# A change to a kernel

A Trainium2 kernel in raw Bass for eight cores. Each change is traced through the code before it is run; then its result is given, and at the end why.

## The inputs

From the reference program:

~~~python
D_MODEL = 1024
BATCH = 16
SEQ = 2048
DEPTH = 1
HEAD_DIM = 64
HEADS_PER_GROUP = 4
DILATION_GROUPS = ((128, 1), (512, 4), (2048, 16))
N_ATT_GROUPS = len(DILATION_GROUPS)
N_ATT_HEADS = N_ATT_GROUPS * HEADS_PER_GROUP
ATT_WIDTH = N_ATT_HEADS * HEAD_DIM
ATT_OUT_WIDTH = HEADS_PER_GROUP * HEAD_DIM
BLOCK = 128
POOL_WINDOWS = (2, 4, 8, 16)
N_POOL_GROUPS = len(POOL_WINDOWS)
POOL_WIDTH = D_MODEL
POOL_GROUP_WIDTH = POOL_WIDTH // N_POOL_GROUPS
IN_WIDTH = 3 * ATT_WIDTH + POOL_WIDTH + 2 * D_MODEL
D_FF = -(-8 * D_MODEL // (3 * 256)) * 256
N_ADA = 6
DEEPNORM_ALPHA = (2.0 * DEPTH) ** 0.25
DEEPNORM_BETA = (8.0 * DEPTH) ** -0.25
LN_EPS = 1e-5
kernel_name = "hybrid_dilated_attn_pool_deepnorm_adaln"
def setup_inputs(seed: int = 0) -> dict:
    key = jax.random.key(seed)
    ks = jax.random.split(key, 20)
    f32 = jnp.float32
    nrm = lambda k, shape, s: jax.random.normal(k, shape, f32) * s
    w_in = nrm(ks[3], (DEPTH, D_MODEL, IN_WIDTH), D_MODEL ** -0.5)
    w_in = w_in.at[:, :, 2 * ATT_WIDTH:3 * ATT_WIDTH].multiply(DEEPNORM_BETA)
    return {
        "x": nrm(ks[0], (BATCH, SEQ, D_MODEL), 1.0),
        "c": nrm(ks[1], (BATCH, D_MODEL), 1.0),
        "w_ada": nrm(ks[2], (DEPTH, D_MODEL, N_ADA * D_MODEL), 0.5 * D_MODEL ** -0.5),
        "b_ada": nrm(ks[4], (DEPTH, N_ADA * D_MODEL), 0.02),
        "w_in": w_in,
        "w_branch_att": nrm(ks[5], (DEPTH, ATT_OUT_WIDTH, D_MODEL), ATT_OUT_WIDTH ** -0.5),
        "w_pool_group": nrm(ks[6], (DEPTH, N_POOL_GROUPS, POOL_GROUP_WIDTH, POOL_GROUP_WIDTH), POOL_GROUP_WIDTH ** -0.5),
        "pool_scale": 1.0 + nrm(ks[7], (DEPTH, POOL_WIDTH), 0.1),
        "w_branch_pool": nrm(ks[8], (DEPTH, POOL_WIDTH, D_MODEL), POOL_WIDTH ** -0.5),
        "w_out": nrm(ks[9], (DEPTH, D_MODEL, D_MODEL), DEEPNORM_BETA * D_MODEL ** -0.5),
        "ln1_g": 1.0 + nrm(ks[10], (DEPTH, D_MODEL), 0.02),
        "ln1_b": nrm(ks[11], (DEPTH, D_MODEL), 0.02),
        "w_gate": nrm(ks[12], (DEPTH, D_MODEL, D_FF), D_MODEL ** -0.5),
        "w_up": nrm(ks[13], (DEPTH, D_MODEL, D_FF), D_MODEL ** -0.5),
        "w_down": nrm(ks[14], (DEPTH, D_FF, D_MODEL), DEEPNORM_BETA * D_FF ** -0.5),
        "ln2_g": 1.0 + nrm(ks[15], (DEPTH, D_MODEL), 0.02),
        "ln2_b": nrm(ks[16], (DEPTH, D_MODEL), 0.02),
    }
~~~

## The kernel

This version passes the check below. Parts that the changes do not touch are left out, as marked.

~~~python
import contextlib
import math
import numpy as np
import concourse.bass as bass
import concourse.mybir as mybir
from concourse.ap import AP
from concourse.bass_utils import run_bass_kernel_spmd
F32 = mybir.dt.float32
BF16 = mybir.dt.bfloat16
ALU = mybir.AluOpType
AF = mybir.ActivationFunctionType
P = 128
D = 1024
KC = 8
S = 2048
HALF = 1024
# ... lines 17 to 25 left out
NW = 6
# ... lines 27 to 38 left out
def const_tables():
# ... lines 40 to 44 left out
    bias = np.empty((128, 12, 256), np.float32)
# ... lines 46 to 67 left out
class Reg:
    __slots__ = ("w", "r")
    def __init__(self):
        self.w = None
        self.r = {}
# ... lines 73 to 78 left out
class Arena:
# ... lines 80 to 85 left out
    def R(self, off, n):
        return self.regs[off // self.gran:(off + n - 1) // self.gran + 1]
    def A(self, off, dims, p0=0, np_=P):
        return AP(self.tensor, p0 * self.pitch + off, [[self.pitch, np_]] + [list(d) for d in dims])
class K:
# ... lines 91 to 94 left out
        self.act = Eng(nc.scalar, self.sem("tl_act"))
        self.dve = Eng(nc.vector, self.sem("tl_dve"))
# ... lines 97 to 100 left out
    def sem(self, name):
        return self.es.enter_context(self.nc.semaphore(name))
    def sb(self, name, shape, dt):
        return self.es.enter_context(self.nc.sbuf_tensor(name, shape, dt))
# ... lines 105 to 131 left out
    def op(self, e, fn, reads=(), writes=()):
        if self.dry:
            return
        self._waits(e, reads, writes)
        e.tl.cnt += 1
        fn().then_inc(e.tl.sem, 1)
        self._record(e.tl, e.tl.cnt, reads, writes)
    def group(self, fns, reads=(), writes=(), inc=True):
        if self.dry:
            return
        e = self.pe
        self._waits(e, reads, writes)
        for fn in fns:
            ins = fn()
        tick = e.tl.cnt + 1
        if inc:
            ins.then_inc(e.tl.sem, 1)
            e.tl.cnt = tick
        self._record(e.tl, tick, reads, writes)
    def dma(self, q, tl, xfers, reads=(), writes=()):
# ... lines 152 to 164 left out
def build_program():
# ... lines 166 to 191 left out
    with contextlib.ExitStack() as es:
        k = K(nc, es)
        PE, ACT, DVE, POOL, SP = k.pe, k.act, k.dve, k.pool, k.sp
        bias_t = k.sb("bias_t", [P, 12, 256], F32)
        bands_t = k.sb("bands_t", [P, 12, 128], BF16)
        corr_t = k.sb("corr_t", [P, 4, 16], F32)
        onesm = k.sb("onesm", [P, P], BF16)
        ones_t = k.sb("ones_t", [P, 64], BF16)
        cT_t = k.sb("cT_t", [P, KC, NB], F32)
        scT_t = k.sb("scT_t", [P, KC, NB], BF16)
        badaT_t = k.sb("badaT_t", [P, 48], F32)
        modT = k.sb("modT", [P, 48, NB], F32)
        prm = k.sb("prm", [P, 5, KC], F32)
        A1 = k.sb("A1", [P, KC, NB], F32)
        A2 = k.sb("A2", [P, KC, NB], F32)
        G2 = k.sb("G2", [P, KC, NB], F32)
        B2 = k.sb("B2", [P, KC, NB], F32)
        GA = k.sb("GA", [P, 2, KC, NB], F32)
        eps_t = k.sb("eps_t", [P, 1], F32)
        watt = k.sb("watt", [P, 2, D], BF16)
        hT = k.sb("hT", [P, KC, S], BF16)
        attT = k.sb("attT", [P, 2, S], BF16)
        wring = k.sb("wring", [P, NW, KC * 256], BF16)
        T1 = k.sb("T1", [P, 8192], F32)
        T2 = k.sb("T2", [P, 8192], BF16)
# ... lines 217 to 222 stand in the diff
        st_t = k.sb("st_t", [P, 5, 512], F32)
        psum = [es.enter_context(nc.psum_tensor(f"ps{i}", [P, 512], F32)) for i in range(8)]
        ps_reg = [Reg() for _ in range(8)]
        ps_held = [False] * 8
        ps_next = [0]
        def new_bank(hold=False):
            for _ in range(16):
                i = ps_next[0]
                ps_next[0] = (i + 1) % 8
                if not ps_held[i]:
                    ps_held[i] = hold
                    return i
            raise RuntimeError("no psum bank")
        def ps_ap(bk, off, dims):
            b_ = psum[bk][:]
            return AP(b_.tensor, b_.offset + off, [[512, P]] + [list(d) for d in dims])
        aT1 = Arena(T1, 8192, 512)
        aT2 = Arena(T2, 8192, 512)
# ... lines 241 to 246 stand in the diff
        T3f_pitch = T3f.ap[0][0]
        sgp = sg_t[:].ap[0][0]
        def t4b(off, dims):
            return AP(T4b.tensor, T4b.offset + off, [[T4b_pitch, P]] + [list(d) for d in dims])
        def actT_ap(fl, off, n):
            return t4b(fl * 1024 + off, [[1, n]])
        def actT_regs(fl, off, n=512):
            return aT4.R((fl * 1024 + off) // 2, n // 2)
        def sg_ap(off, n, p0=0, np_=P):
            return AP(sg_t[:].tensor, sg_t[:].offset + p0 * sgp + off, [[sgp, np_], [1, n]])
        r_hT = [[Reg() for _ in range(4)] for _ in range(KC)]
        r_attT = [[Reg() for _ in range(4)] for _ in range(2)]
        r_w = [Reg() for _ in range(NW)]
        r_const = Reg()
        r_c0 = Reg()
        r_sc = Reg()
        r_mp = [Reg() for _ in range(4)]
        r_ones = Reg()
        r_xg = Reg()
        r_m2 = Reg()
        r_sg = [Reg() for _ in range(4)]
        r_t12 = [Reg() for _ in range(4)]
        r_ybs = [Reg() for _ in range(6)]
        r_st = [Reg() for _ in range(5)]
        r_watt = Reg()
        r_bands = Reg()
# ... lines 273 to 285 left out
        def pump():
            if k.dry:
                return
            while ring["free"] and ring["emitted"] < len(plan):
                j = ring["emitted"]
                s = ring["free"].pop(0)
                fn, rds = plan[j]
# ... lines 293 to 297 left out
        def wload(fn, rds=()):
# ... lines 299 to 312 left out
        def wv(slot, kk, c0, n):
            if slot >= NW:
                return hT[:, slot - NW, kk * 256 + c0: kk * 256 + c0 + n]
            return wring[:, slot, kk * 256 + c0: kk * 256 + c0 + n]
# ... lines 317 to 320 left out
        def mm_group(bank, cols, pairs, reads, inc=True):
            n = len(pairs)
            fns = [lambda lhsT=lhsT, rhs=rhs, i=i: nc.tensor.matmul(
# ... lines 324 to 326 left out
        def run(units, bg=None, per=1):
            for u in units:
                u()
                for _ in range(per):
                    if bg:
                        bg.pop(0)()
# ... lines 333 to 351 left out
        def mod_unit(it):
            rm = r_mp[it % 4] if it < 8 else r_m2
            sl = wload(wfull(w_ada[it]), [r_xg] if it == 8 else ())
            bk = new_bank()
            fns = []
# ... lines 357 to 363 left out
            j0 = 2 * it
# ... lines 365 to 380 left out
        def s0_first():
# ... lines 382 to 389 left out
            def load(tt, after):
                rds = [] if k.dry else [ring["landed"][after]]
                src = xT[0].rearrange("(k p) t -> p k t", p=P)[:, :, tt * 512:(tt + 1) * 512]
# ... lines 393 to 401 left out
            def mod(tt, m):
                src, regs = stage(tt, m)
# ... lines 404 to 447 left out
        def qk_units(ph, eng=None):
# ... lines 449 to 451 left out
            units = []
            for tt in range(4):
                for mc in range(2):
                    def u(mc=mc, tt=tt):
                        if mc == 0 and tt == 0:
                            st["s"] = wload(wfull(w_qk[ph]), [r_xg] if ph == 1 else ())
                        sl = st["s"]
                        bk = new_bank()
                        mm_group(bk, (0, 512), [(wv(sl, kk, mc * 128, 128), hT[:, kk, tt * 512:(tt + 1) * 512]) for kk in range(KC)],
                                 reads=[r_w[sl]] + [r_hT[kk][tt] for kk in range(KC)])
                        o = base + mc * 2048
                        if g == 0:
                            src, dst = psum[bk][:, :], aT2.A(o + 512 * tt, [[1, 512]])
                            regs = aT2.R(o + 512 * tt, 512)
                        elif g == 1:
                            src, dst = ps_ap(bk, 0, [[1, 4], [4, 128]]), aT2.A(o + 128 * tt, [[512, 4], [1, 128]])
                            regs = aT2.R(o, 2048)
                        else:
                            src, dst = ps_ap(bk, 0, [[1, 16], [16, 32]]), aT2.A(o + 32 * tt, [[128, 16], [1, 32]])
                            regs = aT2.R(o, 2048)
                        copy_evac(eng or k.evac_eng(), dst, src, 0.125 if mc == 0 else None, [ps_reg[bk]], regs)
                        if mc == 1 and tt == 3:
                            wfree(sl)
                    units.append(u)
            return units
        def v_units(g, eng=None):
            st = {}
            units = []
            for pr in range(8):
                def u(pr=pr):
                    if pr == 0:
                        st["s"] = wload(wfull(w_v[g]))
                    sv = st["s"]
                    gb = 2 * pr
                    bk = new_bank()
                    for j in range(2):
                        ts = tok_slice(g, gb + j)
                        tts = sorted(set([ts.start // 512, (ts.stop - 1) // 512])) if g == 0 else range(4)
                        mm_group(bk, (j * 256, j * 256 + 256), [(hT[:, kk, ts], wv(sv, kk, 0, 256)) for kk in range(KC)],
                                 reads=[r_w[sv]] + [r_hT[kk][t_] for kk in range(KC) for t_ in tts], inc=(j == 1))
                    copy_evac(eng or k.evac_eng(), aT3.A(gb * 256, [[1, 512]]), psum[bk][:, :], None, [ps_reg[bk]], aT3.R(gb * 256, 512))
                    if pr == 7:
                        wfree(sv)
                units.append(u)
            return units
        def pt_ap(sidx, rel, dims):
            if sidx < 8:
                return aT3.A(4096 + sidx * 512 + rel, dims)
            return t4b(4096 + (sidx - 8) * 512 + rel, dims)
        def pt_regs(sidx):
            if sidx < 8:
                return aT3.R(4096 + sidx * 512, 512)
            return aT4.R(2048 + (sidx - 8) * 256, 256)
        def att_parts(ph):
# ... lines 506 to 509 left out
            qkr = aT2.R(qo, 4096)
            def scores(pr):
                gb2 = 2 * pr
                ws = [256 if ((gb2 + j) % nb) < nb - 1 else 128 for j in range(2)]
                sbk = [new_bank(), new_bank()]
                fns = []
                for j in range(2):
                    gb = gb2 + j
                    for e_ in range(2):
                        kT = aT2.A(ko + gb * 128, [[1, 128]], p0=64 * e_, np_=64)
                        qT = aT2.A(qo + gb * 128, [[1, ws[j]]], p0=64 * e_, np_=64)
# ... lines 521 to 544 stand in the diff
                fns, rds = [], [r_ones]
                def acc(e_, col, lh, rh, first, final):
                    fns.append(lambda: nc.tensor.matmul(psum[ob][64 * e_:64 * e_ + 64, col:col + 128], lh, rh, start=first, stop=final))
                for j in range(2):
                    gb = gb2 + j
                    keys = [(gb, pr, j * 256)]
                    if gb % nb > 0:
                        keys.insert(0, (gb - 1, pr - 1, 384) if j == 0 else (gb - 1, pr, 128))
                    for (kb, kp, rel) in keys:
                        rds += aT3.R(kb * 256, 256) + pt_regs(kp % NPT) + pt_regs(NPT + kp % NPT)
                    for den in range(2):
                        for i, (kb, kp, rel) in enumerate(keys):
                            for e_ in range(2):
                                lh = ones_t[:] if den else aT3.A(kb * 256 + (2 * hp + e_) * 64, [[1, 64]])
                                acc(e_, den * 256 + j * 128, lh, pt_ap(NPT * e_ + kp % NPT, rel, [[1, 128]]), i == 0, i == len(keys) - 1)
                k.group(fns, reads=rds, writes=[ps_reg[ob]])
                src = ps_ap(ob, 0, [[256, 2], [1, 256]])
                o = 2 * hp * 2048
                if g == 0:
                    dst = aT1.A(o + 128 * gb2, [[2048, 2], [1, 256]])
                    aregs = aT1.R(o + 128 * gb2, 256) + aT1.R(o + 2048 + 128 * gb2, 256)
                    copy_evac(ACT if pr % 2 == 0 else DVE, dst, src, None, [ps_reg[ob]], aregs)
                    return
                if g == 1:
                    t0 = 512 * (gb2 % 4) + gb2 // 4
                    dst = aT1.A(o + t0, [[2048, 2], [4, 256]])
                    aregs = aT1.R(o + t0, 1024) + aT1.R(o + 2048 + t0, 1024)
                else:
                    src = ps_ap(ob, 0, [[256, 2], [128, 2], [1, 128]])
# ... lines 574 to 590 left out
        def att_all(fills):
            parts = [att_parts(ph) for ph in range(6)]
            vnext = {ph: v_units(ph // 2 + 1, ACT) for ph in (1, 3)}
            for t in range(26):
                fill = list(fills[t])
# ... lines 596 to 606 left out
                    ph, sp = divmod(t, 4)
                    for pr in (2 * sp, 2 * sp + 1):
                        post += parts[ph][0](pr)
                n = max(len(fill), 1)
                for i in range(max(n, len(post))):
                    if i < len(post):
                        post[i]()
                    if i < len(fill):
                        fill[i]()
        def p1_proj_units(pg_, hf):
# ... lines 617 to 623 stand in the diff
                def u(gi=gi, grp=grp):
                    if gi == 0:
                        st["s"] = wload(wfull(w_pi[pg_]))
                    sp_ = st["s"]
                    bk = new_bank()
                    for j, tau in enumerate(grp):
                        tk0 = t0 + 128 * (tau - 1)
                        mm_group(bk, (j * 256, j * 256 + 256),
                                 [(hT[:, kk, tk0:tk0 + 128], wv(sp_, kk, 0, 256)) for kk in range(KC)],
# ... lines 633 to 638 stand in the diff
            return units
        def p1_band_units(pg_, hf):
            wpool = POOL_W[pg_]
            ui = pg_ % 2
            units = []
            for cc in range(2):
                for tq in range(2):
                    def u(cc=cc, tq=tq):
                        pc = 2 * pg_ + cc
# ... lines 648 to 655 stand in the diff
                            opening = hf == 0 and tau == 1
# ... lines 657 to 663 stand in the diff
                            k.op(DVE, lambda: nc.vector.tensor_tensor(
                                aT2.A(pc * 1024, [[1, 16]]), psum[bk][:, 0:16], corr_t[:, pg_, :], ALU.mult),
                                reads=[ps_reg[bk], r_const], writes=regs)
                    units.append(u)
            return units
        def p1_units(hf):
            pr_ = [p1_proj_units(g, hf) for g in range(4)]
            bd = [p1_band_units(g, hf) for g in range(4)]
            return pr_[0] + pr_[1] + bd[0] + pr_[2] + bd[1] + pr_[3] + bd[2] + bd[3]
        def fold_units():
            ybp = ybs_t[:].ap[0][0]
            def wpg_ap(ec, g, c0):
                return AP(ybs_t[:].tensor, ybs_t[:].offset + ec * 1024 + g * 256 + c0, [[ybp, P], [1, 128]])
            def fetch():
                k.dma(SP, tl_pg, [(sg_ap(0, 2048), w_pgT.rearrange("p a g c -> p (a g c)"))], writes=r_sg)
            def prep():
                for ec in range(2):
                    for g in range(4):
                        o = ec * 1024 + g * 256
                        k.op(DVE, lambda o=o, g=g, ec=ec: nc.vector.tensor_scalar(
                            AP(ybs_t[:].tensor, ybs_t[:].offset + o, [[ybp, P], [1, 256]]), sg_ap(o, 256),
                            prm[:, 4, 2 * g + ec:2 * g + ec + 1], None, ALU.mult),
                            reads=r_sg + [r_const], writes=r_ybs)
            units = [fetch, prep]
            st = {}
            for m2 in range(4):
                for q in range(4):
                    def u(m2=m2, q=q):
                        if q == 0:
                            st["s"] = wload(wfull(w_bp[m2]))
                        sl = st["s"]
                        bk = new_bank()
                        for j in range(2):
                            kk = 2 * q + j
                            g, cc = kk // 2, kk % 2
                            mm_group(bk, (j * 256, j * 256 + 256),
                                     [(wpg_ap(ec, g, cc * 128), wv(sl, 2 * g + ec, 0, 256)) for ec in range(2)],
                                     reads=[r_w[sl]] + r_ybs, inc=(j == 1))
                        stg = u_t[:, m2 % 2, 0:8, :]
                        copy_evac(ACT, stg[:, 2 * q:2 * q + 2, :], psum[bk][:, :].rearrange("p (a c) -> p a c", c=256), None,
                                  [ps_reg[bk]], [aU[m2 % 2]])
                        if q == 3:
                            wfree(sl)
                            k.dma(SP, tl_f[m2 % 2], [(wfold[m2], stg)], reads=[aU[m2 % 2]], writes=[r_fold[m2]])
# ... lines 708 to 710 left out
        stat = {}
        def stats_feed(key, m, c0, w):
            yoff = m * 1024 + c0
            yreg = aT1.R(yoff, w)
            ysrc = aT1.A(yoff, [[1, w]])
            i0 = 2 * (feed["n"] % 3)
            feed["n"] += 1
            k.op(ACT, lambda: nc.scalar.copy(ybs_t[:, i0, 0:w], ysrc), reads=yreg, writes=[r_ybs[i0]])
            k.op(ACT, lambda: nc.scalar.activation(ybs_t[:, i0 + 1, 0:w], ysrc, AF.Square), reads=yreg, writes=[r_ybs[i0 + 1]])
            feed["q"].append((key, m, i0, w))
            while len(feed["q"]) > 2:
                stats_pe()
        def stats_pe():
            key, m, i0, w = feed["q"].pop(0)
            if m == 0:
                stat[key] = (new_bank(hold=True), new_bank(hold=True))
            for j in range(2):
                bk = stat[key][j]
                k.group([lambda bk=bk, j=j: nc.tensor.matmul(psum[bk][:, 0:w], onesm[:], ybs_t[:, i0 + j, 0:w], start=(m == 0), stop=(m == KC - 1))],
                        reads=[r_ybs[i0 + j], r_ones], writes=[ps_reg[bk]])
        def stats_flush():
            while feed["q"]:
                stats_pe()
        def ln_moments(key, si, w=512):
            bm, bq = stat[key]
            s1 = 2 + 2 * si
            k.op(ACT, lambda: nc.scalar.copy(st_t[:, s1, 0:w], psum[bm][:, 0:w]), reads=[ps_reg[bm]], writes=[r_st[s1]])
            k.op(ACT, lambda: nc.scalar.activation(st_t[:, 0, 0:w], psum[bm][:, 0:w], AF.Square), reads=[ps_reg[bm]], writes=[r_st[0]])
        def ln_rstd(key, si, w=512):
            bm, bq = stat[key]
            s0 = 1 + 2 * si
            k.op(DVE, lambda: nc.vector.tensor_tensor(st_t[:, 0, 0:w], psum[bq][:, 0:w], st_t[:, 0, 0:w], ALU.subtract),
                 reads=[ps_reg[bq], r_st[0]], writes=[r_st[0]])
            k.op(ACT, lambda: nc.scalar.activation(st_t[:, 0, 0:w], st_t[:, 0, 0:w], AF.Ln, bias=eps_t[:, 0:1]),
                 reads=[r_st[0], r_ones], writes=[r_st[0]])
# ... lines 746 to 751 stand in the diff
            k.op(DVE, lambda: nc.vector.tensor_tensor(yap, yap, st_t[:, 2 + 2 * si, 0:w], ALU.subtract),
                 reads=yreg + [r_st[2 + 2 * si]], writes=yreg)
        def ln_scale(m, c0, w, si):
            yoff = m * 1024 + c0
            yap, yreg = aT1.A(yoff, [[1, w]]), aT1.R(yoff, w)
            k.op(DVE, lambda: nc.vector.tensor_tensor(yap, yap, st_t[:, 1 + 2 * si, 0:w], ALU.mult),
                 reads=yreg + [r_st[1 + 2 * si]], writes=yreg)
        def ln1_chunk(b, m, tt):
            ln_scale(m, tt * 512, 512, tt)
            yoff = m * 1024 + tt * 512
            k.op(ACT, lambda: nc.scalar.activation(
                h2ap(m, tt), aT1.A(yoff, [[1, 512]]), AF.Identity, bias=sc(B2, m, b), scale=sc(G2, m, b)),
                reads=aT1.R(yoff, 512) + [r_m2], writes=h2regs(m, tt))
        def ln1_steps(b, tt):
            cen = [lambda m=m: ln_center(m, tt * 512, 512, tt) for m in range(KC)]
            fin = [lambda m=m: ln1_chunk(b, m, tt) for m in range(KC)]
            out = [cen[0]]
            for m in range(KC):
                if m + 1 < KC:
                    out.append(cen[m + 1])
                out.append(fin[m])
            return out
        def x1_chunks(tt):
            def mk(m):
                def f():
                    yoff = m * 1024 + tt * 512
                    yap, yreg = aT1.A(yoff, [[1, 512]]), aT1.R(yoff, 512)
                    k.op(ACT, lambda: nc.scalar.activation(yap, yap, AF.Identity, bias=prm[:, 1, m:m + 1], scale=prm[:, 0, m:m + 1]),
                         reads=yreg + [r_const], writes=yreg)
                return f
# ... lines 782 to 788 stand in the diff
                     reads=yreg + [r_const], writes=yreg)
                oi = oix[0]
# ... lines 791 to 798 stand in the diff
        def d1_units(b, hf):
            t0 = hf * HALF
            st = {}
            units = []
            for m in range(KC):
                for tt in range(2):
                    def u(m=m, tt=tt):
                        m2, mi = m // 2, m % 2
                        if mi == 0 and tt == 0:
                            st["a"] = wload(wfull(w_ga[m2]))
# ... lines 809 to 811 left out
                        tk = slice(t0 + tt * 512, t0 + tt * 512 + 512)
                        hrd = [r_hT[kk][2 * hf + tt] for kk in range(KC)]
                        b_ga = new_bank()
                        mm_group(b_ga, (0, 512), [(wv(sga, kk, mi * 128, 128), hT[:, kk, tk]) for kk in range(KC)], reads=[r_w[sga]] + hrd)
                        b_gb = new_bank()
                        mm_group(b_gb, (0, 512), [(wv(sgb, kk, mi * 128, 128), hT[:, kk, tk]) for kk in range(KC)], reads=[r_w[sgb]] + hrd)
                        b_a = new_bank()
                        mm_group(b_a, (0, 512), [(watt[:, kc, m * 128:(m + 1) * 128], attT[:, kc, tk]) for kc in range(2)],
                                 reads=[r_watt] + [r_attT[kc][2 * hf + tt] for kc in range(2)])
                        b_b = new_bank()
                        mm_group(b_b, (0, 512), [(wv(sbp, kk, mi * 128, 128), aT2.A(kk * 1024 + tt * 512, [[1, 512]])) for kk in range(KC)],
                                 reads=[r_w[sbp]] + [r_ for kk in range(KC) for r_ in aT2.R(kk * 1024 + tt * 512, 512)])
# ... lines 824 to 826 left out
                        si = 2 * (tt % 2)
# ... lines 828 to 841 left out
        def x_loads(b, hf):
            t0 = hf * HALF
            for m in range(KC):
                k.dma(SP, tl_y[m], [(aT1.A(m * 1024, [[1, HALF]]), xT[b, m * P:(m + 1) * P, t0:t0 + HALF])], writes=aT1.R(m * 1024, 1024))
        def y_step(bk, gsel, m, b, c0, w=512):
            yoff = m * 1024 + c0
# ... lines 848 to 854 left out
                def u():
                    if tt == 0 and m % 2 == 0:
                        st[m // 2] = wload(wfull(w_out[m // 2]))
                    so, mi = st[m // 2], m % 2
                    bk = new_bank()
                    mm_group(bk, (0, 512), [(wv(so, kk, mi * 128, 128), aT3.A(kk * 1024 + tt * 512, [[1, 512]])) for kk in range(KC)],
                             reads=[r_w[so]] + [r_ for kk in range(KC) for r_ in aT3.R(kk * 1024 + tt * 512, 512)])
                    if tt == 1 and mi == 1:
                        wfree(so)
                    y_step(bk, 0, m, b, tt * 512)
                    stats_feed((b, 1, tt), m, tt * 512, 512)
                return u
            return [[mk(tt, m) for m in range(KC)] for tt in range(2)]
        def f1_unit(b, f0, fl, tt, st):
            def u():
                c = fl // 2
                if ("g", c) not in st:
                    st["g", c] = wload(wfull(w_gate[(f0 + fl) // 2]))
                    st["u", c] = wload(wfull(w_up[(f0 + fl) // 2]))
                sgt, sup = st["g", c], st["u", c]
                fo = ((f0 + fl) % 2) * 128
                h2r = [r_ for kk in range(KC) for r_ in h2regs(kk, tt)]
                bg = new_bank()
                mm_group(bg, (0, 512), [(wv(sgt, kk, fo, 128), h2ap(kk, tt)) for kk in range(KC)], reads=rw(sgt) + h2r)
                bu = new_bank()
                mm_group(bu, (0, 512), [(wv(sup, kk, fo, 128), h2ap(kk, tt)) for kk in range(KC)], reads=rw(sup) + h2r)
                f1_close(fl, tt, st, bg, bu)
            return u
        def f1_close(fl, tt, st, bg, bu):
# ... lines 884 to 889 left out
            si = six[0]
# ... lines 891 to 893 left out
        def h2ap(kk, tt):
            return aT2.A(kk * 1024 + tt * 512, [[1, 512]])
        def h2regs(kk, tt):
            return aT2.R(kk * 1024 + tt * 512, 512)
        def f2_unit(b, nf, m, c0, slots, free, w=512):
            def u():
                sd, mi = slots[m // 2], m % 2
                bk = new_bank()
                mm_group(bk, (0, w), [(wv(sd, kf, mi * 128, 128), actT_ap(kf, c0, w)) for kf in range(nf)],
                         reads=[r_w[sd]] + [r_ for kf in range(nf) for r_ in actT_regs(kf, c0, w)])
                if free:
                    wfree(sd)
                y_step(bk, 1, m, b, c0, w)
# ... lines 907 to 910 left out
        def f1_block(b, f0, fls, tt, st, pre):
            banks, slots = [], []
            for fl in fls:
                c = fl // 2
                if ("g", c) not in st:
                    st["g", c] = wload(wfull(w_gate[(f0 + fl) // 2]))
                    st["u", c] = wload(wfull(w_up[(f0 + fl) // 2]))
                for nm in ("g", "u"):
                    banks.append(new_bank())
                    slots.append((st[nm, c], ((f0 + fl) % 2) * 128))
# ... lines 921 to 930 stand in the diff
            t0 = hf * HALF
            last = b == NB - 1 and hf == 1
            if hf == 1:
                run(p1_units(1), bg, 1)
            while bg:
                bg.pop(0)()
            x_loads(b, hf)
            run(d1_units(b, hf))
            da, db = d2_units(b)
            ca, cb = ln1_steps(b, 0), ln1_steps(b, 1)
            run(da)
            run(db[:2])
            ln_moments((b, 1, 0), 0)
            db[2]()
            ln_rstd((b, 1, 0), 0)
            ca.pop(0)()
            run(db[3:8], ca, 2)
            x1 = x1_chunks(0) + x1_chunks(1)
            for fgi, (f0, f1) in enumerate(FGROUPS[:-1] if last else FGROUPS):
                nf = f1 - f0
                st = {("need", c): 4 for c in range(nf // 2)}
                if fgi == 0:
                    f1_block(b, f0, (0, 1, 2), 0, st, {
                        3: ca + [stats_flush],
                        5: [lambda: ln_moments((b, 1, 1), 1), lambda: ln_rstd((b, 1, 1), 1)]})
                    run([f1_unit(b, f0, 3 + i, 0, st) for i in range(3)], cb, 4)
                    f1_block(b, f0, (0, 1, 2), 1, st, {3: cb})
                    bg = x1
                    run([f1_unit(b, f0, 3 + i, 1, st) for i in range(3)], bg, 3)
                    while len(bg) > 4:
                        bg.pop(0)()
                else:
                    order = [(fl + i, tt) for fl in range(0, nf, 2) for tt in range(2) for i in range(2)]
                    run([f1_unit(b, f0, fl, tt, st) for fl, tt in order], bg, 1)
                slots = {}
                if fgi < len(FGROUPS) - 1:
                    for m2 in range(4):
                        slots[m2] = wload(down_load(f0, f1, m2))
                        run([f2_unit(b, nf, 2 * m2 + mi, tt * 512, slots, mi == 1 and tt == 1) for mi in range(2) for tt in range(2)], bg, 1)
                    if fgi == 0 and hf == 1 and b + 1 < NB:
                        bg = s0_early(b + 1)
                    if fgi == 0 and last:
                        bg = closing_loads(FGROUPS[-1][0])
                elif not last:
                    while bg:
                        bg.pop(0)()
                    bg = ln2_steps(b, t0, 0, 512, 0)
                    for tt in range(2):
                        for m in range(KC):
# ... lines 980 to 995 stand in the diff
            return [mk(q, src[f0 // 2 + i]) for i in range(4) for q, src in ((i, w_gate), (4 + i, w_up))]
        def closing_group(b, t0, bg):
            f0, f1 = FGROUPS[-1]
            nf = f1 - f0
            st = {("need", c): -1 for c in range(4)}
            for c in range(4):
                st["g", c], st["u", c] = NW + c, NW + 4 + c
            slots = {}
            run([f1_unit(b, f0, fl, 0, st) for fl in range(nf)], bg, 1)
            while bg:
                bg.pop(0)()
            for m in range(KC):
# ... lines 1008 to 1022 stand in the diff
                    f2_unit(b, nf, m, c0, slots, False, 256)()
                    stats_feed((b, 2, 1 + q), m, c0, 256)
                    if q == 0:
                        if bg:
                            bg.pop(0)()
                    else:
                        if m == 1:
                            ln_moments((b, 2, 1), 1, 256)
                        elif m == 2:
                            ln_rstd((b, 2, 1), 1, 256)
                            bg = ln2_steps(b, t0, 512, 256, 1)
                        elif m > 2:
                            bg.pop(0)()
                            bg.pop(0)()
            stats_flush()
            ln_moments((b, 2, 2), 0, 256)
            ln_rstd((b, 2, 2), 0, 256)
            return bg + ln2_steps(b, t0, 768, 256, 0)
        def seq_body(b, bg):
# ... lines 1042 to 1099 left out
            run(bd[2] + bd[3], bg, 1)
            bg = half_body(b, 0, bg)
            return half_body(b, 1, bg)
        def emit_all():
# ... lines 1104 to 1108 left out
            while bg:
                bg.pop(0)()
        k.dry = True
        emit_all()
        k.dry = False
        ps_next[0] = 0
        for i_ in range(8):
            ps_held[i_] = False
        k.flip = 0
        for lst in (six, oix):
# ... lines 1119 to 1124 stand in the diff
            nc.sync.wait_ge(tl.sem, tl.cnt)
    return nc
_NC_CACHE = {}
def _get_nc():
    if 0 not in _NC_CACHE:
        _NC_CACHE[0] = build_program()
    return _NC_CACHE[0]
def make_in_maps(inputs):
    f = lambda a: np.ascontiguousarray(np.asarray(a, dtype=np.float32))
    x = f(inputs["x"])
    c = f(inputs["c"])
    vecT = lambda v, n: np.asarray(v, np.float32).reshape(n, P).T
    bias, bands, corr = const_tables()
# ... lines 1138 to 1141 left out
    q, kk, v = w_in[:, 0:768], w_in[:, 768:1536], w_in[:, 1536:2304]
    qk = np.concatenate([np.concatenate([q[:, 128 * i:128 * i + 128], kk[:, 128 * i:128 * i + 128]], axis=1) for i in range(6)], axis=1)
# ... lines 1144 to 1175 left out
~~~

## The check

Each version is built for the chip and then run in the instruction-level simulator with its race detector on. The run must end, and the outputs must be finite and agree with the reference within bounds. A version can fail by a data race, a semaphore race, a deadlock, NaN or inf, wrong values, a read of memory that it has not written, or a refusal by the build. The simulator fills memory that was never written with NaN and refuses most reads of bytes that still belong to an earlier tile.

## Change 1, to the kernel above

~~~diff
--- before.py
+++ after.py
@@ -217,6 +217,7 @@
         T3 = k.sb("T3", [P, 8192], BF16)
         T4 = k.sb("T4", [P, 4096], F32)
         u_t = k.sb("u_t", [P, 2, 9, 256], BF16)
+        uh_t = k.sb("uh_t", [P, 4, 256], BF16)
         sg_t = k.sb("sg_t", [P, 4, 512], F32)
         t12_t = k.sb("t12_t", [P, 4, 512], F32)
         ybs_t = k.sb("ybs_t", [P, 6, 512], BF16)
@@ -241,6 +242,7 @@
         aT3 = Arena(T3, 8192, 128)
         aT4 = Arena(T4, 4096, 256)
         aU = [Reg(), Reg()]
+        r_uh = [Reg() for _ in range(4)]
         T4b = T4[:].bitcast(BF16)
         T4b_pitch = T4b.ap[0][0]
         T3f = T3[:].bitcast(F32)
@@ -521,24 +523,26 @@
                         fns.append(lambda kT=kT, qT=qT, e_=e_, j=j: nc.tensor.matmul(
                             psum[sbk[e_]][:, j * 256:j * 256 + ws[j]], kT, qT, start=True, stop=True))
                 k.group(fns, reads=qkr, writes=[ps_reg[sbk[0]], ps_reg[sbk[1]]])
-                def soft(e_):
+                def soft(e_, exps):
                     h = g * 4 + 2 * hp + e_
                     sidx = NPT * e_ + pr % NPT
                     ti = e_ + 2 * (pr % 2)
                     treg = aT4.R(ti * 512, 512)
                     preg = pt_regs(sidx)
                     segs = [(0, 2, ws[0])] if ws[0] == ws[1] else [(0, 1, ws[0]), (1, 1, ws[1])]
-                    for (j0, nj, w) in segs:
+                    for (j0, nj, w) in (() if exps else segs):
                         tmp = aT4.A(ti * 512 + j0 * 256, [[256, nj], [1, w]])
                         src = ps_ap(sbk[e_], j0 * 256, [[256, nj], [1, w]])
                         bsrc = bias_t[:, h:h + 1, 0:w].broadcast_to([P, nj, w])
                         k.op(DVE, lambda tmp=tmp, src=src, bsrc=bsrc: nc.vector.tensor_tensor(tmp, src, bsrc, ALU.add),
                              reads=[ps_reg[sbk[e_]], r_const], writes=treg)
-                    for (j0, nj, w) in segs:
+                    for (j0, nj, w) in (segs if exps else ()):
                         tmp = aT4.A(ti * 512 + j0 * 256, [[256, nj], [1, w]])
                         pt = pt_ap(sidx, j0 * 256, [[256, nj], [1, w]])
                         k.op(ACT, lambda pt=pt, tmp=tmp: nc.scalar.activation(pt, tmp, AF.Exp), reads=treg, writes=preg)
-                return [lambda: soft(0), lambda: soft(1)]
+                soft(0, False)
+                soft(1, False)
+                return [lambda: soft(0, True), lambda: soft(1, True)]
             def out(pr):
                 gb2 = 2 * pr
                 ob = new_bank()
@@ -617,7 +621,7 @@
             t0 = hf * HALF
             ui = pg_ % 2
             st = {}
-            taus = list(range(1 if hf == 0 else 0, 9))
+            taus = list(range(1, 9))
             grps = [taus[i:i + 2] for i in range(0, len(taus), 2)]
             units = []
             for gi, grp in enumerate(grps):
@@ -633,6 +637,8 @@
                                  reads=[r_w[sp_]] + [r_hT[kk][tk0 // 512] for kk in range(KC)], inc=(j == len(grp) - 1))
                     copy_evac(k.evac_eng(), u_t[:, ui, grp[0]:grp[0] + len(grp), :],
                               psum[bk][:, 0:256 * len(grp)].rearrange("p (a c) -> p a c", c=256), None, [ps_reg[bk]], [aU[ui]])
+                    if hf == 0 and gi == len(grps) - 1:
+                        k.op(ACT, lambda: nc.scalar.copy(uh_t[:, pg_, :], psum[bk][:, 256:512]), reads=[ps_reg[bk]], writes=[r_uh[pg_]])
                     if gi == len(grps) - 1:
                         wfree(sp_)
                 units.append(u)
@@ -648,8 +654,9 @@
                         bk = new_bank()
                         fns = []
                         def mm(c0, n, tau, band, first, final):
+                            src = uh_t[:, pg_, cc * 128:(cc + 1) * 128] if tau == 0 else u_t[:, ui, tau, cc * 128:(cc + 1) * 128]
                             fns.append(lambda: nc.tensor.matmul(
-                                psum[bk][:, c0:c0 + n], u_t[:, ui, tau, cc * 128:(cc + 1) * 128], bands_t[:, pg_ * 3 + band, 0:n],
+                                psum[bk][:, c0:c0 + n], src, bands_t[:, pg_ * 3 + band, 0:n],
                                 start=first, stop=final))
                         for s_ in range(4):
                             tau = 1 + 4 * tq + s_
@@ -657,7 +664,7 @@
                             mm(s_ * 128, 128, tau, 2 if opening else 0, True, opening)
                             if not opening:
                                 mm(s_ * 128, 16, tau - 1, 1, False, True)
-                        k.group(fns, reads=[aU[ui], r_bands], writes=[ps_reg[bk]])
+                        k.group(fns, reads=[aU[ui], r_uh[pg_], r_bands], writes=[ps_reg[bk]])
                         regs = aT2.R(pc * 1024 + tq * 512, 512)
                         copy_evac(k.evac_eng(), aT2.A(pc * 1024 + tq * 512, [[1, 512]]), psum[bk][:, :], 1.0 / wpool, [ps_reg[bk]], regs)
                         if hf == 0 and tq == 0:
@@ -746,6 +753,57 @@
             k.op(ACT, lambda: nc.scalar.activation(st_t[:, s0, 0:w], st_t[:, 0, 0:w], AF.Exp, scale=-0.5), reads=[r_st[0]], writes=[r_st[s0]])
             ps_held[bm] = False
             ps_held[bq] = False
+        t12b = t12_t[:].bitcast(BF16)
+        pfeed = {"n": 0, "q": []}
+        def pair_buf(i, j):
+            return ybs_t[:, 2 * i + j, :] if i < 3 else t12b[:, i - 3, 512 * j:512 * j + 512]
+        def pair_regs(i):
+            return r_ybs[2 * i:2 * i + 2] if i < 3 else [r_t12[i - 3]]
+        def pair_feed(key, m, c0):
+            yoff = m * 1024 + c0
+            yreg = aT1.R(yoff, 512)
+            ysrc = aT1.A(yoff, [[1, 512]])
+            i0 = pfeed["n"] % 7
+            pfeed["n"] += 1
+            k.op(ACT, lambda: nc.scalar.copy(pair_buf(i0, 0), ysrc), reads=yreg, writes=pair_regs(i0))
+            k.op(ACT, lambda: nc.scalar.activation(pair_buf(i0, 1), ysrc, AF.Square), reads=yreg, writes=pair_regs(i0))
+            pfeed["q"].append((key, m, i0))
+            if len(pfeed["q"]) > 4:
+                pair_pe(3)
+        def pair_pe(n):
+            fns, rds, wrs = [], [r_ones], []
+            for _ in range(n):
+                key, m, i0 = pfeed["q"].pop(0)
+                if m == 0:
+                    stat[key] = new_bank(hold=True)
+                bk = stat[key]
+                for j in range(2):
+                    fns.append(lambda bk=bk, j=j, m=m, i0=i0: nc.tensor.matmul(
+                        psum[bk][64 * j:64 * j + 64, :], onesm[:, 0:64], pair_buf(i0, j), start=(m == 0), stop=(m == KC - 1)))
+                rds += pair_regs(i0)
+                wrs.append(ps_reg[bk])
+            k.group(fns, reads=rds, writes=wrs)
+        def pair_flush():
+            if pfeed["q"]:
+                pair_pe(len(pfeed["q"]))
+        def pair_moments(key, si):
+            bk = stat[key]
+            s1 = 2 + 2 * si
+            mean = psum[bk][0:64, :]
+            k.op(ACT, lambda: nc.scalar.activation(st_t[64:128, 0, :], mean, AF.Square), reads=[ps_reg[bk]], writes=[r_st[0]])
+            for p0 in (0, 64):
+                k.op(ACT, lambda p0=p0: nc.scalar.copy(st_t[p0:p0 + 64, s1, :], mean), reads=[ps_reg[bk]], writes=[r_st[s1]])
+        def pair_rstd(key, si):
+            bk = stat[key]
+            s0 = 1 + 2 * si
+            var = st_t[64:128, 0, :]
+            k.op(DVE, lambda: nc.vector.tensor_tensor(var, psum[bk][64:128, :], var, ALU.subtract),
+                 reads=[ps_reg[bk], r_st[0]], writes=[r_st[0]])
+            k.op(ACT, lambda: nc.scalar.activation(var, var, AF.Ln, bias=eps_t[64:128, 0:1]),
+                 reads=[r_st[0], r_ones], writes=[r_st[0]])
+            for p0 in (0, 64):
+                k.op(ACT, lambda p0=p0: nc.scalar.activation(st_t[p0:p0 + 64, s0, :], var, AF.Exp, scale=-0.5), reads=[r_st[0]], writes=[r_st[s0]])
+            ps_held[bk] = False
         def ln_center(m, c0, w, si):
             yoff = m * 1024 + c0
             yap, yreg = aT1.A(yoff, [[1, w]]), aT1.R(yoff, w)
@@ -782,7 +840,6 @@
             return [mk(m) for m in range(KC)]
         def ln2_steps(b, t0, c0, w, si):
             def fin(m):
-                ln_scale(m, c0, w, si)
                 yoff = m * 1024 + c0
                 yap, yreg = aT1.A(yoff, [[1, w]]), aT1.R(yoff, w)
                 k.op(ACT, lambda: nc.scalar.activation(yap, yap, AF.Identity, bias=prm[:, 3, m:m + 1], scale=prm[:, 2, m:m + 1]),
@@ -791,8 +848,17 @@
                 oix[0] = (oi + 1) % 8
                 k.dma(SP, tl_o[oi], [(outT[b, m * P:(m + 1) * P, t0 + c0:t0 + c0 + w], yap)], reads=yreg)
             out = []
-            for m in range(KC):
-                out += [lambda m=m: ln_center(m, c0, w, si), lambda m=m: fin(m)]
+            for m in range(KC + 1):
+                def one(m=m):
+                    if m > 0:
+                        fin(m - 1)
+                    if m < KC:
+                        ln_center(m, c0, w, si)
+                def two(m=m):
+                    ln_scale(m, c0, w, si)
+                out.append(one)
+                if m < KC:
+                    out.append(two)
             return out
         oix = [0]
         six = [0]
@@ -921,10 +987,15 @@
             for kk in range(KC):
                 for f in pre.get(kk, ()):
                     f()
-                for bk, (sl, fo) in zip(banks, slots):
-                    k.group([lambda bk=bk, sl=sl, fo=fo: nc.tensor.matmul(
-                        psum[bk][:, :], wv(sl, kk, fo, 128), h2ap(kk, tt), start=(kk == 0), stop=(kk == KC - 1))],
-                        reads=[r_w[sl]] + h2regs(kk, tt), writes=[ps_reg[bk]], inc=(kk == KC - 1))
+                if kk < KC - 2:
+                    for bk, (sl, fo) in zip(banks, slots):
+                        k.group([lambda bk=bk, sl=sl, fo=fo: nc.tensor.matmul(
+                            psum[bk][:, :], wv(sl, kk, fo, 128), h2ap(kk, tt), start=(kk == 0), stop=False)],
+                            reads=[r_w[sl]] + h2regs(kk, tt), writes=[ps_reg[bk]], inc=False)
+            for bk, (sl, fo) in zip(banks, slots):
+                k.group([lambda bk=bk, sl=sl, fo=fo, kk=kk: nc.tensor.matmul(
+                    psum[bk][:, :], wv(sl, kk, fo, 128), h2ap(kk, tt), start=False, stop=(kk == KC - 1)) for kk in (KC - 2, KC - 1)],
+                    reads=[r_w[sl]] + h2regs(KC - 2, tt) + h2regs(KC - 1, tt), writes=[ps_reg[bk]])
             for i, fl in enumerate(fls):
                 f1_close(fl, tt, st, banks[2 * i], banks[2 * i + 1])
         def half_body(b, hf, bg):
@@ -980,16 +1051,16 @@
                             if tt == 0 and m % 2 == 0:
                                 slots[m // 2] = wload(down_load(f0, f1, m // 2))
                             f2_unit(b, nf, m, tt * 512, slots, tt == 1 and m % 2 == 1)()
-                            stats_feed((b, 2, tt), m, tt * 512, 512)
-                            if tt == 1 and m == 1:
-                                ln_moments((b, 2, 0), 0)
-                            if tt == 1 and m == 2:
-                                ln_rstd((b, 2, 0), 0)
-                            if tt == 1 and m >= 3:
+                            pair_feed((b, 2, tt), m, tt * 512)
+                            if tt == 1 and m == 3:
+                                pair_moments((b, 2, 0), 0)
+                            if tt == 1 and m == 4:
+                                pair_rstd((b, 2, 0), 0)
+                            if tt == 1 and m >= 5:
                                 bg.pop(0)()
             if last:
                 return closing_group(b, t0, bg)
-            return [lambda: None, stats_flush, lambda: ln_moments((b, 2, 1), 1), lambda: ln_rstd((b, 2, 1), 1)] + bg + ln2_steps(b, t0, 512, 512, 1)
+            return [lambda: None, pair_flush, lambda: pair_moments((b, 2, 1), 1), lambda: pair_rstd((b, 2, 1), 1)] + bg + ln2_steps(b, t0, 512, 512, 1)
         def closing_loads(f0):
             def mk(q, src):
                 return lambda: k.dma(POOL, tl_h[q], [(hT[:, q, :].rearrange("p (k c) -> p k c", c=256), src)], writes=r_hT[q])
@@ -1008,15 +1079,18 @@
                 if m % 2 == 0:
                     slots[m // 2] = wload(down_load(f0, f1, m // 2))
                 f2_unit(b, nf, m, 0, slots, False)()
-                stats_feed((b, 2, 0), m, 0, 512)
+                pair_feed((b, 2, 0), m, 0)
             units = [f1_unit(b, f0, fl, 1, st) for fl in range(nf)]
             units[0]()
-            stats_flush()
-            ln_moments((b, 2, 0), 0)
+            pair_flush()
+            pair_moments((b, 2, 0), 0)
             units[1]()
-            ln_rstd((b, 2, 0), 0)
+            pair_rstd((b, 2, 0), 0)
             bg = ln2_steps(b, t0, 0, 512, 0)
-            run(units[2:], bg, 2)
+            for u in units[2:]:
+                u()
+                bg.pop(0)()
+                bg.pop(0)()
             for q in range(2):
                 c0 = 512 + 256 * q
                 for m in range(KC):
@@ -1119,6 +1193,8 @@
             lst[0] = 0
         feed["n"] = 0
         feed["q"] = []
+        pfeed["n"] = 0
+        pfeed["q"] = []
         stat.clear()
         emit_all()
         for tl in tl_o:
~~~

### Trace

1. The diff, hunk by hunk.
- New SBUF tensor `uh_t` [128, 4, 256] bf16 and registers `r_uh[0..3]`.
- `soft(e_, exps)`: the DVE bias adds are emitted inside `scores`, the ACT exps stay deferred. Touches `sbk`, `aT4` slot `ti`, `pt` slots.
- `taus` is 1..8 for both halves.
- ACT copies `psum[bk][:, 256:512]` into `uh_t[:, pg_]` at `hf == 0`, last group.
- Band matmuls read `uh_t` for `tau == 0` and list `r_uh[pg_]`.
- New `pair_*` functions: buffers in `ybs_t` and `t12_t`, one held bank, `st_t` slots 0, `s0`, `s1`.
- `ln2_steps`: 17 steps instead of 16, `ln_scale` separated.
- `f1_block`: the last two `kk` are grouped per bank.
- `half_body` and `closing_group` call `pair_*`; `pfeed` is reset after the dry pass.

2. Space. `uh_t` adds 4·256·2 = 2048 bytes per partition. With NB = 2 (16 batches, 8 cores): bias_t 12288, bands_t 3072, corr_t 256, onesm 256, ones_t 128, cT_t 64, scT_t 32, badaT_t 192, modT 384, prm 160, A1/A2/G2/B2 256, GA 128, eps_t 4, watt 4096 give 21316. hT 32768, attT 8192, wring 24576, T1 32768, T2 16384, T3 16384, T4 16384, u_t 9216 give 156672. sg_t 8192, t12_t 8192, ybs_t 6144, st_t 10240 give 32768. The old total is 210756, the new one 212804. The Trainium skill, "SBUF — State Buffer", gives 224 KiB less 16 KiB of scratch, about 208 KiB. Padding each tensor to 32 bytes adds 28 (eps_t); padding to 64 adds 92. The margin is very small, so it only just fits.

3. Attention. Can `scores(pr+1)` overwrite a `tmp` whose exp is not yet emitted? `ti = e_ + 2 * (pr % 2)` gives 0, 1 for pr = 0 and 2, 3 for pr = 1; each `t` handles `(2*sp, 2*sp+1)`. The loop over `max(n, len(post))` emits all four exps before the next `t`. The next adds list `writes=treg`, so they wait for those exps, recorded with `reads=treg`. The adds list `ps_reg[sbk[e_]]`, recorded before any fill allocates a bank. Lines 596 to 606 are left out. The printed lines order every access.

4. The carried tile. With `taus` 1..8 the groups are [1,2] … [7,8]; columns 256:512 of the last bank hold tau 8, tokens 896..1023. The old tau 0 at `hf == 1` started at 1024 − 128 = 896: same tokens, same `w_pi[pg_]`. At `hf == 0`, tau 1 is `opening`, so `mm(..., tau - 1, ...)` is skipped and tau 0 is never read. At `hf == 1` the read follows the write through `r_uh[pg_]`. The next batch's write waits for that read. `fold_units` stages in `u_t[..., 0:8, :]` and leaves `uh_t` alone.

5. Neighbours of the new copy. Just before it stands `copy_evac(k.evac_eng(), ..., psum[bk][:, 0:256 * len(grp)]..., None, [ps_reg[bk]], [aU[ui]])`, reading columns 0:512 of the same bank on all 128 partitions. The new op has `reads=[ps_reg[bk]], writes=[r_uh[pg_]]`. Both name the bank as a read only; `Reg` keeps one writer `w` and readers `r`, and the destinations differ, so nothing printed links the two. If `evac_eng()` returns DVE, both wait for the same PE tick and start together. The Trainium skill, "PSUM — Partial Sum Buffer", states that a ScalarE read and a VectorE read of one bank and quadrant collide, with wrong data. Which engine is chosen? `k.flip = 0` is reset before the real pass, which points to alternation; the body of `evac_eng` and `_waits` is left out. Under strict alternation, the order `pr0 + pr1 + bd0 + pr2 + bd1 + pr3` in `p1_units` has four evacuations per block, so the last groups sit at positions 4, 8, 16, 24, all of one parity. Lines 1042 to 1099, which drive `hf == 0`, are left out, so the parity cannot be fixed. The question remains open: ACT makes it two reads on one engine, DVE makes it an unordered pair.

6. Pair buffers. `t12b` is [128, 4, 1024] bf16; index 3..6 maps to rows 0..3, columns 0:512 and 512:1024, guarded by `r_t12[i-3]`. The queue holds at most 5 entries against 7 buffers, and a reused buffer waits for its PE reader. The other users of `t12_t` are left out. A queued buffer must survive until its matmul: in the non-last case only `f2_unit` and LN steps intervene. In `closing_group`, `units[0]()` runs with feeds 6, 7 queued; 48 earlier feeds make n = 54, 55, index 5 and 6, rows 2 and 3 of `t12_t`. Whether `f1_close` writes those rows is not printed.

7. Queue timing, 16 feeds. Pops occur at feeds 5 (entries 0–2), 8 (3–5), 11 (6, 7, 8), 14 (9–11). Feed 11 is tt = 1, m = 2, so key 0 is complete before `pair_moments` at m = 3. Entries 12–15 go in `pair_flush`, second in the returned list. In `closing_group` two entries remain and are flushed before `pair_moments`. Counts agree.

8. Accumulation. Mean goes to partitions 0:64, mean of squares to 64:128 of one bank, each with `start=(m == 0)`. Per the PSUM rules cited above, a first matmul clears only the quadrants it writes, so the groups are independent. `onesm[:, 0:64]` gives M = 64, and the attention `acc` writes outputs at partition 64 likewise; the column tile follows the output start.

9. Moments. ACT reads `psum[bk][0:64]` and writes `st_t[64:128, 0]`, then both halves of `s1`. Starts are 0 and 64, quadrant boundaries. The DVE subtract has one PSUM and one SBUF input, both at 64. It reads `r_st[0]`, so it follows the Square, but not the two ACT copies of the mean; those read quadrants 0–1 while DVE reads 2–3, which does not collide. `Ln` uses `eps_t[64:128]` with input at 64. Slot 0 is written on 64:128 before it is read there. `ps_held[bk] = False` comes after all readers are recorded.

10. `ln2_steps`. Order per chunk: center, scale, then `fin` in the next `one`, chained by `yreg`. In `closing_group`, nf = 8 gives 6 units and 12 pops, 5 remain; q = 0 pops them at m = 0..4. At q = 1, m = 1, `bg` is empty, so replacing it at m = 2 loses nothing; 10 pops leave 7, which are returned. The final `ln_moments(..., 0, 256)` and `ln_rstd(..., 0, 256)` overwrite slots 2 and 1, whose steps are all emitted. In the non-last case 3 pops leave 14, returned before the si = 1 steps.

11. `f1_block`. `pre` keys 3 and 5 are both reached before the final groups. The old matmul lambda read `kk` at once and still does. Ticks of `inc=False` groups point to the next PE increment; with `stats_flush` at kk = 3 this is unchanged. `ln_rstd` at kk = 5 waits on banks already incremented. The `cb` steps at kk = 3 write `h2regs` chunks that kk 0–2 already read? `run(..., cb, 4)` pops 12 of 16, completing `fin` 0..5 except the last four steps (fin 5, cen 7, fin 6, fin 7); those write chunks 5–7, unread so far. No cycle arises.

12. Weighing. No fault is certain from the printed lines. The build fits by under 200 bytes. The riskiest new access is the ACT copy into `uh_t` beside the evacuation of the same bank; its read-after-write side is closed by `reads=[ps_reg[bk]]` and `r_uh[pg_]`, and the read pair collides only if the unprinted engine choice is DVE and no wait is added. The `t12_t` reuse ranks second. A pass is forecast, with a PSUM conflict the main alternative.

Verdict before the run: it passes the check (chance of passing: 62 in 100).

### Result

The version failed with a data race.

~~~text
PsumBankConflict: PSUM bank conflict (core 0): DVE READ(ps5) and the earlier Activation READ(ps5) both use PSUM bank 5, partitions 0-31, and nothing orders them: the earlier instruction is Activation instruction #212 and engine DVE is only synchronized with Activation instructions through #210.
Prior Instruction I-3285 : ACT TensorCopy out=[dt.bfloat16@uh_t_set:[[1024, 128], [1, 256]]] in=[dt.float32@ps5_set+256:[[512, 128], [1, 256]]]  update:S[tl_act]++1
Current Instruction I-3283 : DVE TensorCopy out=[dt.bfloat16@u_t_set+1792:[[4608, 128], [1, 512]]] in=[dt.float32@ps5_set:[[512, 128], [1, 512]]]  update:S[tl_dve]++1
~~~

## Trying a fix

Step 5 found this fault. In bank ps5, DVE I-3283 evacuates 512 columns into u_t while Activation I-3285 (#212) copies the last 256 into uh_t; DVE is synchronized only through #210. Reading tau 8 from u_t under aU[ui] orders the copy after the evacuation.

~~~diff
--- before.py
+++ after.py
@@ -639,5 +639,5 @@
                               psum[bk][:, 0:256 * len(grp)].rearrange("p (a c) -> p a c", c=256), None, [ps_reg[bk]], [aU[ui]])
                     if hf == 0 and gi == len(grps) - 1:
-                        k.op(ACT, lambda: nc.scalar.copy(uh_t[:, pg_, :], psum[bk][:, 256:512]), reads=[ps_reg[bk]], writes=[r_uh[pg_]])
+                        k.op(ACT, lambda: nc.scalar.copy(uh_t[:, pg_, :], u_t[:, ui, 8, :]), reads=[aU[ui]], writes=[r_uh[pg_]])
                     if gi == len(grps) - 1:
                         wfree(sp_)
~~~

The copy no longer touches PSUM, so the bank has one reader, and aU[ui] makes ACT wait for the evacuation that wrote tau 8. Later writers of u_t wait for the copy. The bf16 values are the same and no space is added. pair_moments and pair_rstd share a bank but in different quadrants. The remaining risk is a hidden second fault, chiefly the t12_t rows that queued pairs hold across units[0] in closing_group, since f1_close is left out. Chance of passing: 85 in 100.

The patched version passed the check.

The run confirms that the ordered SBUF copy clears the report and that no second fault shows in the simulator; the patched version was not run on a chip. The patch cures the fault and keeps the carried tile. It gives up the overlap of the copy with a DVE evacuation. That the copy waits for the evacuation, and later writers of `u_t` for the copy, rests on the left-out `_waits`. No run tested the other hunks alone.

## Why change 1 failed

The deciding rule is in the Trainium skill, "PSUM — Partial Sum Buffer": two engines may not access one bank and quadrant at once, read against read included. Before the change the evacuation was the bank's only reader, so no order between readers was needed. A chip would be harmed whenever the two reads overlap: the same page gives a collision error and mostly wrong data for the readers (not run).

The trace in hindsight. Step 5 found the pair and the rule, then left it: "The question remains open". Step 12 went wrong: "collides only if the unprinted engine choice is DVE" was followed by a pass forecast, which needed ACT at each of these evacuations. One DVE choice suffices. The printed `k.evac_eng()` fixes no engine, unlike `copy_evac(ACT, ...)` in `fold_units`.

The parity argument used `p1_units`, whose printed call is `p1_units(1)`, where the copy is skipped. Step 12 did rank this pair as the riskiest access, but an unordered pair with nothing printed to close it should have decided the forecast.

Smaller corrections: in step 11, 12 pops complete `fin` 0..4; its list of the remaining four steps is right. The "nf = 8" of step 10 and the count of 48 in step 6 rest on unprinted constants and call order. Step 6 is also wrong that only `f2_unit` and LN steps intervene in the non-last case: after the first half, `run(p1_units(1), bg, 1)` runs two projection units before `pair_flush`; their printed lines touch neither `ybs_t` nor `t12_t`. After the second half of a batch the list goes to left-out lines of `emit_all` and `seq_body`, so what runs there before `pair_flush` is not printed. In step 2, padding to 64 bytes adds 124 (eps_t 60, scT_t 32, prm 32), so 92 is wrong. The `t12_t` reuse is unchanged in the patched version, so it was not a fault that the check finds.

To carry over. When a change adds a second reader of a PSUM bank under hand-kept read and write lists, check whether the existing reader can run on another engine over the same quadrants. Two reads create no wait, so a helper-chosen engine counts as a possible collision unless the helper is shown to give the other reader's engine, a line pins it to that engine, or something orders the two.
